# A change to a kernel

A Trainium2 kernel in Tile. Each change is traced through the code before it is run; then its result is given, and at the end why.

## The inputs

From the reference program:

~~~python
D_MODEL = 1024
BATCH = 1
SEQ = 1024
DEPTH = 2
DEC_BATCH = 8
DEC_SEQ = 1
PAST_LEN = 8192
PAGE_SIZE = 128
N_MIXERS = 2
N_CONV_LAYERS = (DEPTH + 1) // 2
N_RWKV_LAYERS = DEPTH // 2
N_META = 16
CONV_WIDTH = 31
CONV_BUF = CONV_WIDTH - 1
HEAD_SIZE = 64
N_HEADS = D_MODEL // HEAD_SIZE
D_FF = 4 * D_MODEL
DECAY_LORA = 64
AAA_LORA = 64
GATE_LORA = 128
RMS_EPS = 1e-6
LN_EPS = 1e-5
GN_EPS = 64e-5
L2_EPS = 1e-12
kernel_name = "hybrid_conformer_conv_rwkv7_step"
_drawn_inputs = setup_inputs
def setup_inputs(seed: int = 0) -> dict:
    key = jax.random.key(seed)
    ks = iter(jax.random.split(key, 64))
    D = D_MODEL
    NC = N_CONV_LAYERS
    NR = N_RWKV_LAYERS
    def nrm(shape, scale):
        return jax.random.normal(next(ks), shape, jnp.float32) * scale
    def uni(shape, lo, hi):
        return jax.random.uniform(next(ks), shape, jnp.float32, lo, hi)
    return {
        "x_prompt": nrm((BATCH, SEQ, D), 1.0),
        "x_sample": nrm((DEC_BATCH, DEC_SEQ, D), 1.0),
        "state_conv": nrm((NC, DEC_BATCH, CONV_BUF, D), 0.5),
        "state_shift": nrm((NR, DEC_BATCH, D), 1.0),
        "state_wkv": nrm((NR, DEC_BATCH, N_HEADS, HEAD_SIZE, HEAD_SIZE), 0.3),
        "meta_tokens": nrm((N_META, D), 1.0),
        "norm_mix": 1.0 + nrm((DEPTH, D), 0.05),
        "norm_mlp": 1.0 + nrm((DEPTH, D), 0.05),
        "norm_final": 1.0 + nrm((D,), 0.05),
        "conv_w_pw1": nrm((NC, D, 2 * D), D ** -0.5),
        "conv_b_pw1": nrm((NC, 2 * D), 0.02),
        "conv_w_dw": nrm((NC, CONV_WIDTH, D), CONV_WIDTH ** -0.5),
        "conv_b_dw": nrm((NC, D), 0.02),
        "conv_ln_g": 1.0 + nrm((NC, D), 0.05),
        "conv_ln_b": nrm((NC, D), 0.02),
        "conv_w_pw2": nrm((NC, D, D), D ** -0.5),
        "conv_b_pw2": nrm((NC, D), 0.02),
        "rwkv_x_mix": uni((NR, 6, D), 0.0, 1.0),
        "rwkv_w_r": nrm((NR, D, D), D ** -0.5),
        "rwkv_w_k": nrm((NR, D, D), D ** -0.5),
        "rwkv_w_v": nrm((NR, D, D), D ** -0.5),
        "rwkv_w_o": nrm((NR, D, D), D ** -0.5),
        "rwkv_w0": uni((NR, D), -3.0, 1.0),
        "rwkv_w1": nrm((NR, D, DECAY_LORA), 0.5 * D ** -0.5),
        "rwkv_w2": nrm((NR, DECAY_LORA, D), 0.5 * DECAY_LORA ** -0.5),
        "rwkv_a0": nrm((NR, D), 0.1),
        "rwkv_a1": nrm((NR, D, AAA_LORA), 0.5 * D ** -0.5),
        "rwkv_a2": nrm((NR, AAA_LORA, D), 0.5 * AAA_LORA ** -0.5),
        "rwkv_g1": nrm((NR, D, GATE_LORA), D ** -0.5),
        "rwkv_g2": nrm((NR, GATE_LORA, D), GATE_LORA ** -0.5),
        "rwkv_k_k": 0.85 + nrm((NR, D), 0.05),
        "rwkv_k_a": 1.0 + nrm((NR, D), 0.05),
        "rwkv_r_k": nrm((NR, N_HEADS, HEAD_SIZE), 0.1),
        "rwkv_gn_g": 1.0 + nrm((NR, D), 0.05),
        "rwkv_gn_b": nrm((NR, D), 0.02),
        "w_mlp_in": nrm((DEPTH, D, D_FF), D ** -0.5),
        "w_mlp_out": nrm((DEPTH, D_FF, D), D_FF ** -0.5),
    }
def setup_inputs(seed=0):
    import zlib
    import numpy as np
    out = dict(_drawn_inputs(seed))
    spreads = {}
    factors = {'conv_b_pw1': 2.681, 'conv_ln_b': 3.063, 'rwkv_gn_g': 3.55, 'rwkv_gn_b': 8.0}
    for name, (base, spread) in spreads.items():
        noise = np.random.default_rng([zlib.crc32(name.encode()), seed]).standard_normal(out[name].shape)
        drawn = base * np.exp(spread * noise) if base else spread * noise
        out[name] = __import__('jax').numpy.asarray(drawn.astype(out[name].dtype))
    for name, factor in factors.items():
        out[name] = (out[name] * factor).astype(out[name].dtype)
    return out
~~~

## The kernel

This version passes the check below. Parts that the changes do not touch are left out, as marked.

~~~python
from contextlib import ExitStack, nullcontext
from itertools import chain
import concourse.bass as bass
import concourse.tile as tile
from concourse import mybir
from concourse.masks import make_identity
F32 = mybir.dt.float32
F32R = mybir.dt.float32r
BF16 = mybir.dt.bfloat16
AF = mybir.ActivationFunctionType
ALU = mybir.AluOpType
AX = mybir.AxisListType
PSUM = bass.MemoryType.PSUM
P = 128
D = 1024
KT = D // P
# ... lines 17 to 24 left out
HS = 64
# ... lines 26 to 29 left out
N1 = 272
# ... lines 31 to 37 left out
L2_EPS = 1e-12
HALF = [slice(0, HS), slice(HS, P)]
def hybrid_step(tc, x_prompt, x_sample, state_conv, state_shift, state_wkv, meta_tokens,
# ... lines 41 to 50 left out
    with ctx:
        def pool(stack, name, bufs, **kw):
            return stack.enter_context(tc.tile_pool(name=name, bufs=bufs, reuse_waits="tile", **kw))
        consts = pool(ctx, "consts", 1)
        ident = consts.tile([P, P], F32, name="ident")
        make_identity(nc, ident)
# ... lines 57 to 59 left out
        for i, e in enumerate((RMS_EPS, LN_EPS, GN_EPS)):
            nc.vector.memset(eps_t[:, i:i + 1], e)
        nc.scalar.activation(eps_t[:, 3:4], eps_t[:, 0:1], AF.Sqrt)
# ... lines 63 to 107 left out
        def open_tmp(stack, nmax, tag, bufs=3, stats=True, **kw):
            cur["n"] = cur["wide"] = nmax
            cur["tmp"] = pool(stack, f"tmp{tag}", bufs, **kw)
            if stats:
                cur["stat"] = pool(stack, f"stat{tag}", 1, **kw)
        def stat(name, tag, bufs, w=None):
            return cur["stat"].tile([P, w or cur["n"]], F32, name=name, tag=tag, bufs=bufs)
        def open_weights(stack, raw_bufs, bufs, tag):
# ... lines 116 to 118 left out
            cur["bufs"] = bufs
        kept_place = tc.keep_in_program_order
        def split(hi, lo, src, eng_lo):
            nc.scalar.copy(hi, src)
            return eng_lo.tensor_sub(lo, src, hi.bitcast(F32))
# ... lines 124 to 128 left out
        def load_w(src, shape, name, eng_lo, tag="w", raw=None, keep=False):
# ... lines 130 to 132 left out
            nb = cur["bufs"][tag]
            hi = cur["wsp"].tile([P, 8 * P], F32R, name=f"{name}_hi", tag=tag + "h", bufs=nb)
            lo = cur["wsp"].tile([P, 8 * P], F32R, name=f"{name}_lo", tag=tag + "l", bufs=nb)
# ... lines 136 to 139 left out
            for c in range(0, a * b, step):
                cs = slice(c, min(c + step, a * b))
# ... lines 142 to 163 left out
        def dense(w, act, n, name, fill=None):
            ps = bank(f"ps_{name}")
            for k in range(KT):
                mm3(ps[:, :n], (w[0][:, k, :], w[1][:, k, :]), [tile_of(part, k)[:, :n] for part in act], k == 0, k == KT - 1)
# ... lines 168 to 172 left out
        def new_acts(pl, name, nmax):
            return [[pl.tile([P, nmax], F32R, name=f"{name}_{q}{k}", tag=f"act{q}{k}") for k in range(KT)] for q in "hl"]
# ... lines 175 to 179 left out
        def mean_parts(src, n, name, square, tag="acc"):
            accs = []
            for i, eng in enumerate((nc.gpsimd, nc.vector)):
                acc = stat(f"acc_{name}{i}", f"{tag}{i}", 1)
                ks = range(i, KT, 2)
                for j, k in enumerate(ks):
# ... lines 186 to 195 left out
        def mean_bcast(accs, n, name):
            ps = bank(f"st_{name}", "x")
            for i, acc in enumerate(accs):
                nc.tensor.matmul(ps[:, :n], ones_d, acc[:, :n], start=i == 0, stop=i == len(accs) - 1)
            return ps
        def square_sums(n, name, place, engs, own=False):
            out, first = [], []
            def add(k, src):
                sq = place(k)
                nc.scalar.activation(sq, src, AF.Square)
                i = k % len(engs)
                if k >= KT - 2:
                    out.append(sq)
                elif k < len(engs):
                    (out if own else first).append(sq)
                else:
                    a = b = out[i][:, :n] if i < len(out) else None
                    if a is None:
                        out.append(stat(f"acc_{name}{i}", f"acc{i}", 1))
                        a, b = out[i][:, :n], first[i]
                    engs[i].tensor_add(a, b, sq)
            return add, out
        def rstd_of(ps, n, eps_i, name, tag="rs", bufs=2):
            sd = stat(f"sd_{name}", "sd", 1)
            nc.scalar.activation(sd[:, :n], ps[:, :n], AF.Sqrt, bias=eps_t[:, eps_i:eps_i + 1])
            rs = stat(f"rs_{name}", tag, bufs)
            nc.vector.reciprocal(rs[:, :n], sd[:, :n])
            return rs
        def mlp_in(pl, hv, n, layer, name, sums):
# ... lines 225 to 232 left out
            for k in range(KT):
# ... lines 234 to 236 left out
                nc.vector.scalar_tensor_tensor(lo[:, :n], hv[:, k, :], g, hi[:, :n].bitcast(F32),
                                               op0=ALU.mult, op1=ALU.subtract)
# ... lines 239 to 248 left out
        def filler(points, *streams):
# ... lines 250 to 252 left out
            def fill():
                calls[0] += 1
                for i, (it, n) in enumerate(its):
# ... lines 256 to 264 left out
        def mlp(layer, groups, lag, eng_w, eng_h, fill=None, done=None):
# ... lines 266 to 275 left out
            def inp(j, w, group):
                gn, hv, n, ah, al, rs, hid_pool = group
                if j % 2 == 0:
                    hid[gn, j // 2] = [hid_pool.tile([P, 2, cur["wide"]], F32R, name=f"h{q}{layer}{gn}_{j}", tag=f"h{q}") for q in "hl"]
                hh, hl = hid[gn, j // 2]
                ps = dense(w, (ah, al), n, f"in{layer}_{j}_{gn}", fill)
                with tc.high_priority(offset=HR):
                    s = ps[:, :n]
                    nc.vector.scalar_tensor_tensor(s, s, 0.0, rs()[:, :n], op0=ALU.max, op1=ALU.mult)
                    nc.scalar.activation(s, s, AF.Square)
                    low = split(hh[:, j % 2, :n], hl[:, j % 2, :n], s, eng_h)
                    marks.setdefault(f"hl{gn}", []).append(low.ins)
            def out(b, i, w, group):
                gn, hv, n, ah, al, rs, hid_pool = group
                hh, hl = hid[gn, b]
                for m in range(4):
                    ps = bank(f"out{layer}_{b}_{gn}_{4 * i + m}")
                    for j in range(2):
                        mm3(ps[:, :n], [part[:, j, m * P:(m + 1) * P] for part in w], (hh[:, j, :n], hl[:, j, :n]), j == 0, j == 1)
# ... lines 295 to 299 left out
            def outs(b):
                for i, w in enumerate(load_out(b)):
# ... lines 302 to 328 left out
        with ExitStack() as l0:
# ... lines 330 to 346 left out
            def segments(g):
                c0, n = G0[g]
                out = []
                for c in range(0, n, P):
                    w = min(P, n - c)
                    a, b = c0 + c, c0 + c + w
                    parts = []
                    if a < META:
                        parts.append((0, meta_tokens[a:META, :]))
                    lo, hi = max(a, META), min(b, NP_TOK)
                    if hi > lo:
                        parts.append((lo - a, x_prompt[0, lo - META:hi - META, :]))
                    if b > NP_TOK:
                        parts.append((NP_TOK - a, x_sample.rearrange("b t d -> (b t) d")))
                    out.append((c, w, parts))
                return out
            def load_x(pl, g):
                tiles = []
                for i, (c, w, parts) in enumerate(segments(g)):
                    xt = pl.tile([P, D], F32, name=f"xt{g}_{i}", tag="xt")
                    for r0, src in parts:
                        nc.sync.dma_start(xt[r0:r0 + src.shape[0], :], src)
                    junk = pl.tile([P, D], BF16, name=f"xj{g}_{i}", tag="xj", bufs=1)
                    ss = stat(f"ss{g}_{i}", "ss", 4, 4)
                    nc.scalar.activation(junk[:w, :], xt[:w, :], AF.Square, accum_out=ss[:w, 0:1])
                    nc.scalar.activation(ss[:w, 1:2], ss[:w, 0:1], AF.Sqrt, scale=1.0 / D, bias=eps_t[:w, 0:1])
                    nc.vector.reciprocal(ss[:w, 2:3], ss[:w, 1:2])
# ... lines 374 to 378 left out
            def stage_vecs(i):
                st = cur["raw"].tile([P, D], F32, name=f"stg{i}", tag="raw")[:, :P]
                nc.gpsimd.memset(st, 0.0)
                for q, (name, ap) in enumerate(v for v in vecs if col[v[0]] // P == i):
# ... lines 383 to 385 left out
            def place_vecs(i, st):
                pt = bank("ptp")
                nc.tensor.transpose(pt[:, :P], st, ident)
                nc.vector.tensor_copy(pvec[:, i * P:(i + 1) * P], pt[:, :P])
            def load_dw():
# ... lines 391 to 393 left out
                for k in range(KT):
                    nc.tensor.transpose(pt[:, k * CW:(k + 1) * CW], wst[:, k * P:(k + 1) * P], ident[:CW, :CW])
                nc.vector.tensor_copy(wdw, pt[:, :KT * CW].rearrange("p (k w) -> p k w", k=KT))
            def transpose_x(g, ah, al, between=lambda: None):
# ... lines 398 to 401 left out
                for k in range(KT):
                    ps = bank(f"tx{g}_{k}")
                    for c, w, xt, ss in tiles:
                        nc.tensor.transpose(ps[:, c:c + w], xt[:w, k * P:(k + 1) * P], ident[:w, :w])
# ... lines 406 to 416 left out
                for c, w, xt, ss in tiles:
                    nc.vector.tensor_scalar(dg[:w, c:c + w], ident[:w, :w], ss[:w, 2:3], None, op0=ALU.mult)
                for k in range(KT):
# ... lines 420 to 424 left out
                    nc.vector.scalar_tensor_tensor(al[:, k, :n], ps[:, :n], gk, ah[:, k, :n].bitcast(F32),
                                                   op0=ALU.mult, op1=ALU.subtract)
# ... lines 427 to 430 left out
            def pw1(g, act, fill, ready=()):
                n, npr = G0[g][1], prompt_of(g)
                ws = chain(ready, chain.from_iterable(pw1_weights(g, m) for m in range(len(ready) // 2, KT)))
                for m in range(KT):
# ... lines 435 to 440 left out
                    nc.vector.scalar_tensor_tensor(u[g][:, m, CB:CB + npr], pa[:, :npr], vec("b_pw1", m),
                                                   sg[:, :npr], op0=ALU.add, op1=ALU.mult)
                    if g < 2:
                        nc.gpsimd.tensor_copy(u[g + 1][:, m, :CB], u[g][:, m, npr:npr + CB])
                    else:
                        nc.vector.scalar_tensor_tensor(udec[:, m, :], pa[:, npr:n], vec("b_pw1", m),
                                                       sg[:, npr:n], op0=ALU.add, op1=ALU.mult)
                    fill()
            def conv(g):
                n, ug = prompt_of(g), u[g]
                for pair in range(0, KT, 2):
                    ms = (pair, pair + 1)
                    acc = {m: psc.tile([P, 512], F32, name=f"cv{g}_{m}", tag="cv") for m in ms}
                    for j in range(CW):
                        for m in ms:
                            if j == 0:
                                nc.vector.tensor_scalar(acc[m][:, :n], ug[:, m, 0:n], wdw[:, m, 0:1], vec("b_dw", m),
                                                        op0=ALU.mult, op1=ALU.add)
                            else:
                                nc.vector.scalar_tensor_tensor(acc[m][:, :n], ug[:, m, j:j + n], wdw[:, m, j:j + 1],
                                                               acc[m][:, :n], op0=ALU.mult, op1=ALU.add)
# ... lines 462 to 471 left out
            def conv_dec(c, c_col):
                sd = [decp.tile([P, D], F32, name=f"sdec{i}", tag="st", bufs=2)[:4 * CB, :] for i in range(2)]
# ... lines 474 to 476 left out
                for m in range(KT):
                    win = decp.tile([P, DEC, CW], F32, name=f"win{m}", tag="win")
                    ps = bank(f"pw{m}", "x")
                    for i in range(2):
                        nc.tensor.transpose(ps[:, i * 4 * CB:(i + 1) * 4 * CB], sd[i][:, m * P:(m + 1) * P],
                                            ident[:4 * CB, :4 * CB])
                    nc.scalar.copy(win[:, :, :CB], ps[:, :DEC * CB].rearrange("p (b w) -> p b w", b=DEC))
                    nc.gpsimd.tensor_copy(win[:, :, CB:CW], udec[:, m, :].unsqueeze(2))
                    nc.vector.tensor_mul(win, win, wdw[:, m:m + 1, :].broadcast_to([P, DEC, CW]))
                    kept_place(nc.sync.dma_start(o_conv_sample[0, m, 0:CB - 1, :], state_conv[0, m, 1:CB, :]))
                    rd = decp.tile([P, DEC], F32, name=f"rd{m}", tag="rd")
                    nc.vector.tensor_reduce(rd, win, axis=AX.X, op=ALU.add)
                    nc.scalar.activation(c[:, m, c_col:c_col + DEC], rd, AF.Identity, bias=vec("b_dw", m))
                    yield 1
            def conv_states():
                st = decp.tile([P, D], F32, name="cst", tag="st", bufs=2)
                sdn = decp.tile([P, D], F32, name="csd", tag="st", bufs=2)
                last = prompt_of(2)
                for half in range(2):
                    ps = bank(f"pcs{half}", "x")
                    pd = bank(f"pcd{half}", "x")
                    for q in range(4):
                        m = half * 4 + q
                        nc.tensor.transpose(ps[:CB, q * P:(q + 1) * P], u[2][:, m, last:last + CB], ident)
                        nc.tensor.transpose(pd[:DEC, q * P:(q + 1) * P], udec[:, m, :], ident)
# ... lines 502 to 513 left out
            def ln_silu(g):
                n = G0[g][1]
                c = u[g][:, :, CB:]
                parts = mean_parts(c, n, f"mu{g}", False) if g else csum
                yield MW
                mu = mean_bcast(parts, n, f"mu{g}")
# ... lines 520 to 523 left out
                if g:
                    parts = mean_parts(c, n, f"va{g}", True)
                    yield MW
                    ps = mean_bcast(parts, n, f"va{g}")
# ... lines 528 to 537 left out
                for k in range(KT):
# ... lines 539 to 542 left out
                    split(ah[:, k, :n], al[:, k, :n], s[:, :n], nc.gpsimd)
                    yield 1
            def pw2(g, act, add):
                n = G0[g][1]
                for m in range(KT):
                    w = load_col(conv_w_pw2[0], m, f"p2{g}_{m}", nc.gpsimd)
                    ps = dense(w, act, n, f"o{g}_{m}")
                    nc.vector.scalar_tensor_tensor(h[g][:, m, :n], ps[:, :n], vec("b_pw2", m), h[g][:, m, :n],
                                                   op0=ALU.add, op1=ALU.add)
                    add(m, h[g][:, m, :n])
            def norm_out(g):
# ... lines 554 to 556 left out
                if g < 2:
                    add, parts = square_sums(n, f"d{g}", lambda k: u[g][:, k, :n], (nc.gpsimd,), True)
                else:
                    add, parts = square_sums(n, f"d{g}", lambda k: tt(f"sqd{k}", "t1")[:, :n], (nc.gpsimd, nc.vector))
                for k in range(KT):
                    add(k, hv[:, k, :])
                    yield MW / KT
                rs = mean_bcast(parts, n, f"d{g}")
                sd = stat(f"sd_d{g}", "sd", 1)
                nc.scalar.activation(sd[:, :n], rs[:, :n], AF.Sqrt, bias=eps_t[:, 0:1])
                yield 0.5
                nc.vector.reciprocal(rs[:, :n], sd[:, :n])
                yield 0.5
                for k in range(KT):
                    nc.vector.scalar_tensor_tensor(hv[:, k, :], hv[:, k, :], vec("norm_mix", KT + k), rs[:, :n],
                                                   op0=ALU.mult, op1=ALU.mult)
                    yield 1
                nc.sync.dma_start(d_hn[:, :, c0:c0 + n], hv)
            def post(g):
# ... lines 576 to 579 left out
                add, sums = square_sums(n, f"m0{g}", lambda k: u[g][:, k, :n], (nc.gpsimd, nc.vector), True)
                pw2(g, ln_act[g], add)
# ... lines 582 to 598 left out
            with ExitStack() as s:
# ... lines 600 to 636 left out
                for cs, j, src in ((HALF[0], 1, rwkv_w1[0]), (HALF[1], 4, rwkv_a1[0])):
# ... lines 638 to 642 left out
                for s_, t in enumerate((own, prev)):
# ... lines 644 to 646 left out
            for _ in rest:
                pass
            for g in range(3):
                post(g)
            for _ in norm_out(2):
                pass
        lm = ctx.enter_context(ExitStack())
        masks = pool(lm, "masks", 1)
        m_ar = masks.tile([P, 2 * HS], F32, name="m_ar")
        nc.gpsimd.memset(m_ar, 1.0)
        for i, op in enumerate((ALU.is_gt, ALU.is_ge)):
            v = m_ar[:HS, i * HS:(i + 1) * HS]
            nc.gpsimd.affine_select(out=v, in_=v, compare_op=op, fill=0.0, base=0, pattern=[[1, HS]], channel_multiplier=-1)
        nc.sync.dma_start(m_ar[HS:, :], m_ar[:HS, :])
        def block_ind(w, name, view):
            nb = P // w
            t = masks.tile([P, nb], F32, name=name)
            nc.gpsimd.memset(t, 1.0)
            nc.gpsimd.affine_select(out=t, in_=t, compare_op=ALU.is_ge, fill=0.0, base=0, pattern=[[-w, nb]], channel_multiplier=1)
            nc.gpsimd.affine_select(out=t, in_=t, compare_op=ALU.is_ge, fill=0.0, base=w - 1, pattern=[[w, nb]], channel_multiplier=-1)
            v = view(t)
            q = masks.tile([P, v.shape[1]], F32, name=name + "q")
            nc.vector.tensor_reduce(q, v, axis=AX.X, op=ALU.add)
            return q
        par32 = block_ind(32, "par32", lambda t: t.rearrange("p (b q) -> p q b", q=2))
        nmask = masks.tile([P, 32], F32, name="nmask")
        with tc.issue_after(marks["hl2"][14]):
            nc.vector.tensor_scalar(nmask, m_ar[:, :32], par32[:, 0:1], None, op0=ALU.mult)
        nc.vector.scalar_tensor_tensor(nmask, m_ar[:, 32:HS], par32[:, 1:2], nmask, op0=ALU.mult, op1=ALU.add)
        hsum = masks.tile([P, P], F32, name="hsum")
        nc.vector.memset(hsum, 0.0)
        for sl in HALF:
            nc.vector.memset(hsum[sl, sl], 1.0)
        cur["raw"] = pool(lm, "wrawd", 5)
        cur["mm"] = pool(lm, "psum1", 4, space=PSUM)
        cur["x"] = pool(lm, "psx1", 1, space=PSUM)
        cur["w"] = pool(lm, "psw", 3, space=PSUM)
        lw = ctx.enter_context(ExitStack())
        wn = pool(ctx, "wn", 1, side="right")
# ... lines 686 to 702 stand in the diff
        hvec = lambda b, p: half[:, (b == "a0") * KT + p:(b == "a0") * KT + p + 1]
        wc = masks.tile([P, KT, NCH], F32, name="wc")
        ddec = masks.tile([P, KT, 6, DEC], F32, name="ddec")
        negs = masks.tile([P, 2 * KT], F32, name="negs")
        for i, b in enumerate(("k_k", "k_a")):
            nc.vector.tensor_scalar(negs[:, i * KT:(i + 1) * KT], pvec[:, col[b]:col[b] + KT], -1.0, None, op0=ALU.mult)
        nvec = lambda b, p: negs[:, (b == "k_a") * KT + p:(b == "k_a") * KT + p + 1]
        omka = masks.tile([P, KT], F32, name="omka")
        nc.vector.tensor_scalar(omka, pvec[:, col["k_a"]:col["k_a"] + KT], -1.0, 1.0, op0=ALU.mult, op1=ALU.add)
        hnp = pool(ld, "hnp", 1)
        mixp = pool(ld, "mixp", 24)
        wide = pool(ld, "wided", 4)
        lorap = pool(ld, "lorap", 1)
        pr = pool(ld, "pr", 1)
        lwa = lorap.tile([P, N1], F32, name="lwa")
        def second(parts, name):
            raw = lorap.tile([P, D], F32, name=name)
            for rows, src in parts:
                nc.sync.dma_start(raw[rows], src)
            return blocks_of(raw)
        wg2 = second([(slice(0, P), rwkv_g2[0])], "wg2")
        wa2 = second([(HALF[0], rwkv_w2[0]), (HALF[1], rwkv_a2[0])], "wa2")
        prep, norm, kept, scans, decayed = {}, {}, {}, {}, {}
        sst = cur["raw"].tile([P, D], F32, name="sst", tag="raw")
        nc.scalar.dma_start(sst[:DEC, :], state_shift[0])
        sps = masks.tile([P, KT, DEC], F32, name="sps")
        def shift_in():
            pv = bank("pss", "x")
            for k in range(KT):
                nc.tensor.transpose(pv[:, k * DEC:(k + 1) * DEC], sst[:DEC, k * P:(k + 1) * P], ident[:DEC, :DEC])
            nc.scalar.copy(sps.rearrange("p k b -> p (k b)"), pv[:, :KT * DEC])
        def shift_out(hx, npr):
            so = cur["raw"].tile([P, D], F32, name="so", tag="raw")
            for half in range(2):
                pv = bank(f"pso{half}")
                for q in range(4):
                    nc.tensor.transpose(pv[:DEC + 1, q * P:(q + 1) * P], hx[:, half * 4 + q, npr:npr + DEC + 1], ident)
                nc.scalar.copy(so[:DEC + 1, half * 512:(half + 1) * 512], pv[:DEC + 1, :])
            nc.scalar.dma_start(o_shift_prompt[0], so[0:1, :])
            nc.scalar.dma_start(o_shift_sample[0], so[1:DEC + 1, :])
        def prepare(g):
            c0, n = G1[g]
            npr = min(c0 + n, NP_TOK) - c0
            nm = lambda s, *a: f"{s}{g}" + "".join(f"_{x}" for x in a)
            hx = hnp.tile([P, KT, 1 + N1], F32, name=nm("hx"), tag="hx")
# ... lines 748 to 753 left out
            xx = hnp.tile([P, KT, N1], F32, name=nm("xx"), tag="xx")
            for k in range(KT):
                with tc.issue_after(decayed[g - 1] if g else marks["hl2"][k + 5]):
                    (nc.gpsimd if k % 3 == 2 else nc.vector).tensor_sub(xx[:, k, :npr], hx[:, k, 0:npr], hx[:, k, 1:1 + npr])
                yield
            if npr < n:
                with tc.issue_after(decayed[g - 1]):
                    nc.vector.tensor_sub(xx[:, :, npr:n], sps, hx[:, :, 1 + npr:1 + n])
            def mix(i, k):
                t = mixp.tile([P, N1], F32, name=nm("mx", i, k), tag="mx")
                with nullcontext() if g else tc.issue_after(marks["out2"][2 * (k - KT) + 1 if i == 2 else -1]):
                    nc.vector.scalar_tensor_tensor(t[:, :n], xx[:, k, :n], vec("x_mix", i * KT + k), hx[:, k, 1:1 + n],
                                                   op0=ALU.mult, op1=ALU.add)
                return t[:, :n]
            prep[g] = mix, hx
        def blocks_used():
            for p in range(KT):
                yield "k", 0, p
            for g in range(4):
                for p in range(KT):
                    yield "r", g, p
                    yield "v", g, p
                    if g < 3:
                        for kp in keys_of(p):
                            yield "k", g + 1, kp
        def keys_of(p):
            return [p - 1] * (p > 0) + [p] * (p == KT - 1)
        w_of = {"r": rwkv_w_r[0], "k": rwkv_w_k[0], "v": rwkv_w_v[0]}
        wrkv = col_stream([(w_of[s], p, f"w{s}{g}_{p}") for s, g, p in blocks_used()], 4)
        def proj(w, act, n, name, fill=None):
            ps = bank(f"p{name}")
            for k in range(KT):
                nc.tensor.matmul(ps[:, :n], w[:, k, :], act[k], start=k == 0, stop=k == KT - 1)
                if fill and k in (2, 5):
                    fill()
            return ps
        def keys(g, fill):
            c0, n = G1[g]
            nm = lambda s, *a: f"{s}{g}" + "".join(f"_{x}" for x in a)
            mix = prep[g][0]
            act = [mix(2, k) for k in range(KT)]
# ... lines 795 to 801 stand in the diff
                k_ = kept[g, p] = pr.tile([P, N1], F32, name=nm("st", p), tag="st", bufs=KT + 1)
                nc.scalar.copy(k_[:, :n], ps[:, :n])
                sq = pr.tile([P, N1], F32, name=nm("sq", p), tag="rk", bufs=2)
                nc.scalar.activation(sq[:, :n], ps[:, :n], AF.Square, scale=vec("k_k", p))
# ... lines 806 to 818 stand in the diff
            npr = min(c0 + n, NP_TOK) - c0
            a0 = META if g == 0 else 0
            ch0, ncg = CHUNKS[g]
            nm = lambda s, *a: f"{s}{g}" + "".join(f"_{x}" for x in a)
            smask = hnp.tile([P, N1], F32, name=nm("smask"), tag="smask")
            nc.gpsimd.memset(smask, 1.0)
            nc.gpsimd.memset(smask[:, 0:1], 0.0)
            nc.gpsimd.memset(smask[:, a0:a0 + ncg * HS].rearrange("p (c t) -> p c t", t=HS)[:, :, 0:1], 0.0)
            if npr < n:
                nc.gpsimd.memset(smask[:, npr:n], 0.0)
            mix, hx = prep.pop(g)
            def mixed(i):
                return [mix(i, k) for k in range(KT)]
            HK = KT // 2
            def narrow_w(name, srcs):
                out = []
                for q, src in enumerate(srcs):
                    raw = wide.tile([P, 4 * P], F32, name=nm(name, q) + "_raw", tag="wide")
                    v = raw.rearrange("p (a b) -> p a b", a=4)
                    nc.sync.dma_start(v, src)
                    out.append(v)
                return out
            def narrow(ws, name):
                ps = bank(nm("p", name))[:, :n]
                for k in range(KT):
                    w, j = ws[k // 2], k % 2 * 2
                    nc.tensor.matmul(ps, w[:, j, :], hx[:, k, 1:1 + n], start=k == 0, stop=False)
                    nc.tensor.matmul(ps[:, :npr], w[:, j + 1, :], hx[:, k, :npr], start=False, stop=k == KT - 1 and npr == n)
                    if npr < n:
                        nc.tensor.matmul(ps[:, npr:], w[:, j + 1, :], sps[:, k], start=False, stop=k == KT - 1)
                return ps
            gate_w = lambda: narrow_w("g", [rwkv_g1[0].rearrange("(k p) c -> p k c", p=P)[:, q * HK:(q + 1) * HK] for q in range(2)])
            rate_w = lambda: narrow_w("wa", [d_lr[:, 2 * q:2 * q + 2].rearrange("p k s c -> p (k s) c") for q in range(HK)])
            lg = lorap.tile([P, N1], F32, name=nm("lg"), tag="lg")
            def decay_rate(ws):
                ps = narrow(ws, "wa")
                nc.scalar.activation(lwa[HALF[0], :n], ps[HALF[0]], AF.Tanh)
                nc.scalar.copy(lwa[HALF[1], :n], ps[HALF[1]])
            def gate(ws):
                ps = bank(nm("p", "g"))[:, :n]
# ... lines 859 to 862 left out
            def lora2(w, p, act, name):
                ps = bank(nm("l2", name))
                nc.tensor.matmul(ps[:, :n], w[:, p, :], act[:, :n], start=True, stop=True)
                return ps
            def t_(name, p, tag=None, bufs=1):
                return pr.tile([P, N1], F32, name=nm(name, p), tag=tag or name, bufs=bufs)
            segs = [(slice(ch0, ch0 + ncg), a0, ncg, HS, 0)]
            if g == 0:
                segs.append((slice(0, 1), 0, 1, META, 4))
# ... lines 872 to 884 left out
            def finish(p, rk, ab, vv):
                def trace():
# ... lines 887 to 893 left out
                    pv_ = bank(nm("vt", p))
                    vt = pr.tile([P, 2, P], F32, name=nm("vt", p), tag="vt")
                    pieces = [(i, a0 + i * P, P) for i in range(ncg // 2)] + ([(2, 0, META)] if g == 0 else [])
                    for i, c1, w in pieces:
                        nc.tensor.transpose(pv_[:w, i * P:(i + 1) * P], vv[:, c1:c1 + w], ident)
                    fs_ = slice(p * P, (p + 1) * P)
                    nc.scalar.copy(vt[:, :2].rearrange("p i x -> p (i x)"), pv_[:, :2 * P])
                    nc.scalar.dma_start(d_v[ch0 * HS:(ch0 + ncg) * HS, fs_].rearrange("(i t) x -> t i x", t=P), vt[:, :2])
                    if g == 0:
                        vm = pr.tile([P, 1, P], F32, name=nm("vm", p), tag="vm")
                        nc.scalar.copy(vm[:META, 0], pv_[:META, 2 * P:3 * P])
                        nc.scalar.dma_start(d_v[:META, fs_], vm[:META, 0])
                    n32 = pr.tile([P, 5, 32], F32, name=nm("n32", p), tag="n32")
                    if g == 0:
                        nc.gpsimd.memset(n32[:, 4], 0.0)
                    pn_ = bank(nm("nn", p))
                    for c in range(ncg):
                        for q in range(2):
                            for j in range(2):
                                o, js = 64 * q + 32 * j, slice(32 * j, 32 * j + 32)
                                nc.tensor.matmul(pn_[o:o + 32, c * 32:(c + 1) * 32], ab[HALF[q], c, 2, js], ab[HALF[q], c, 0, js],
                                                 start=True, stop=True, tile_position=(64 * q, o))
                    nc.vector.tensor_mul(n32[:, :ncg], pn_[:, :ncg * 32].rearrange("p (c t) -> p c t", t=32),
                                         nmask.unsqueeze(1).broadcast_to([P, ncg, 32]))
                    if g == 0:
                        pm = bank(nm("nm", p))
                        tok = [slice(64 * q, 64 * q + META) for q in range(2)]
                        for q, o in enumerate(tok):
                            nc.tensor.matmul(pm[o, :META], ab[HALF[q], 4, 2, :META], ab[HALF[q], 4, 0, :META],
                                             start=True, stop=True, tile_position=(64 * q, 64 * q))
# ... lines 924 to 928 left out
                    pb = bank(nm("pk", p))
# ... lines 930 to 935 left out
            for p in range(KT):
                both()
                ps = proj(next(wrkv), act, n, nm("r", p), both if p else first)
                rk2 = pr.tile([P, 2, N1], F32, name=nm("rk2", p), tag="rk2", bufs=2)
# ... lines 940 to 953 left out
                wa = pr.tile([P, 3, N1], F32, name=nm("wa", p), tag="wa", bufs=2)
                nav, am, cum = (wa[:, i, :] for i in range(3))
                pls = [bank(nm("l2", f"{b}{p}")) for b in "wa"]
                for i, pl in enumerate(pls):
                    nc.tensor.matmul(pl[:, :n], wa2[HALF[i], p, :], lwa[HALF[i], :n], start=True, stop=True, tile_position=(HS * i, 0))
# ... lines 959 to 961 left out
                ps = proj(next(wrkv), act_v, n, nm("v", p), both)
# ... lines 963 to 968 left out
                pb = bank(nm("pb", p))
                spread(pb[:, :n], norm[g], p)
                nc.vector.scalar_tensor_tensor(nkk[:, :n], kp[:, :n], nvec("k_k", p), pb[:, :n], op0=ALU.mult, op1=ALU.mult)
                scan = nc.vector.tensor_tensor_scan(cum[:, :n], smask[:, :n], cum[:, :n], 0.0, op0=ALU.mult, op1=ALU.add)
# ... lines 973 to 975 left out
                ex = pr.tile([P, 5, HS + 1], F32, name=nm("ex", p), tag="ex")
# ... lines 977 to 990 left out
                nc.vector.scalar_tensor_tensor(rk[:, :n], rp[:, :n], vec("r_k", p), km[:, :n], op0=ALU.mult, op1=ALU.mult)
                ab = pr.tile([P, 5, 4, HS], F32, name=nm("ab", p), tag="ab", bufs=2)
                for s in segs:
# ... lines 994 to 998 left out
                    keyed = nc.vector.tensor_mul(out(2), two(wa[:, :2, :]), cols(em, s).unsqueeze(2).broadcast_to([P, s[2], 2, s[3]]))
                decayed.setdefault(g, keyed.ins)
                if npr < n:
                    for i, src in enumerate((ex[:, 4, 1:1 + DEC], km[:, npr:n], nkk[:, npr:n], bb[:, npr:n])):
# ... lines 1003 to 1022 left out
        for q in range(2):
            nc.gpsimd.memset(st["sv"][HALF[q], :, q, :], 0.0)
        xas = [wk.tile([P, KT, 2, P], F32, name=f"xa{i}") for i in range(2)]
        for t in xas:
            for q in range(2):
                nc.gpsimd.memset(t[HALF[1 - q], :, q, HS:], 0.0)
        def inverses(c, n):
# ... lines 1030 to 1041 left out
            for j in range(top - 2, 0, -1):
# ... lines 1043 to 1045 left out
                with tc.issue_after(scans[group]) if j == top - 2 else nullcontext():
                    nc.vector.tensor_mul(o, ni[:, :j, j:j + 1].broadcast_to([B, j, wd]), ni[:, j:j + 1, j + 1:top].broadcast_to([B, j, wd]))
# ... lines 1048 to 1056 left out
        w_ = lambda shape, name, c, tag=None, bufs=1: wk.tile(shape, F32, name=f"{name}{c}", tag=tag or name, bufs=bufs)
        n_ = lambda shape, name, c, tag=None, bufs=1: wn.tile(shape, F32, name=f"{name}{c}", tag=tag or name, bufs=bufs)
        kv = lambda t: t.rearrange("p (k v) -> p k v", k=KT)
        flat = lambda t: t.rearrange("p k t -> p (k t)")
        Q = [slice(32 * i, 32 * i + 32) for i in range(4)]
        chunks = {}
        def front(c):
            xa = xas[c % 2]
            for q in range(2):
                nc.sync.dma_start(xa[HALF[q], :, q, :], d_ab[c, HALF[q], :, 0, :])
            bk = w_([P, KT, P], "bk", c)
            nc.sync.dma_start(bk[HALF[0]], d_ab[c, HALF[0], :, 1, :])
            for i in range(2):
                nc.sync.dma_start(bk[HALF[1], :, i * HS:(i + 1) * HS], d_ab[c, HALF[1], :, 1, (1 - i) * HS:(2 - i) * HS])
            nr, no = w_([P, KT, 2, HS], "nr", c, bufs=2), w_([P, KT, 32], "no", c)
            p32 = w_([P, KT, 32], "p32", c, bufs=2)
# ... lines 1073 to 1076 left out
            mask = lambda x: m_ar[:, x].unsqueeze(1).broadcast_to([P, 4, HS])
            for j in range(0, KT, 4):
                ps = [bank(f"A{c}{j}{q}", "w") for q in range(2)]
                for i in range(4):
                    for q in range(2):
                        nc.tensor.matmul(ps[q][:, i * P:(i + 1) * P], bk[HALF[q], j + i, :], xa[HALF[q], j + i, q, :],
                                         start=True, stop=True, tile_position=(64 * q, 0))
                pv = [t.rearrange("p (i x) -> p i x", x=P) for t in ps]
                js = slice(j, j + 4)
                for q in range(2):
                    nc.scalar.copy(no[Q[2 * q], js, :], pv[q][Q[2 * q], :, 32:64])
                for q in range(2):
                    r_k = HALF[1 - q]
                    nc.vector.tensor_mul(xa[r_k, js, q, :HS], pv[q][r_k, :, :HS], mask(slice(0, HS))[r_k])
                for q in range(2):
                    nc.vector.tensor_mul(nr[:, js, q, :], pv[q][:, :, HS:], mask(slice(HS, P)))
# ... lines 1093 to 1104 left out
        def values(c):
            if c < NCH and c <= st["inv"] and c not in landed:
                landed.add(c)
                src = d_v[c * HS:(c + 1) * HS, :].rearrange("t (k q v) -> q t k v", q=2, v=HS)
                for t in (st["sv"], st["uv"]):
                    for q in range(2):
                        (nc.sync if c else nc.gpsimd).dma_start(t[HALF[1 - q], :, q, :], src[q])
        def chunk(c):
# ... lines 1113 to 1120 left out
            def quads(name, pairs, lhs, rhs):
                ps = bank(f"{name}{c}", "w")
                for p in range(KT):
                    for i, o in pairs:
                        nc.tensor.matmul(ps[Q[o], p * 32:(p + 1) * 32], lhs(i, p), rhs(i, p), start=True, stop=True,
                                         tile_position=(32 * i, 32 * o))
# ... lines 1127 to 1133 left out
            for j in range(2):
                nc.vector.tensor_scalar(p64[:, :, 32 * j:32 * j + 32], p32, par32[:, j:j + 1], None, op0=ALU.mult)
            bkt = w_([P, KT, P], "bkt", c)
            for h in range(2):
                ps = bank(f"bT{c}{h}", "w")
                for i in range(4):
                    nc.tensor.transpose(ps[:, i * P:(i + 1) * P], bk[:, h * 4 + i, :], ident)
# ... lines 1141 to 1143 left out
            for p in range(KT):
                for q in range(2):
                    nc.tensor.matmul(ps[HALF[q], p * HS:(p + 1) * HS], xa[:, p, q, :HS], sv[:, p, q, :], start=True, stop=True)
# ... lines 1147 to 1150 left out
            for q in range(2):
                nc.gpsimd.tensor_mul(sw[HALF[q]], sv[HALF[q], :, q, :], wend[HALF[q]].broadcast_to([HS, KT, HS]))
# ... lines 1153 to 1158 left out
            for p in range(KT):
                for q in range(2):
                    nc.tensor.matmul(ps[HALF[q], p * HS:(p + 1) * HS], p64[HALF[q], p, :], w1[HALF[q], p, :], start=True, stop=True)
            nc.vector.tensor_copy(uv[HALF[0], :, 0, :], kv(ps)[HALF[0]])
            nc.scalar.copy(uv[HALF[1], :, 1, :], kv(ps)[HALF[1]])
# ... lines 1164 to 1169 left out
            for p in range(KT):
                for q in range(2):
                    nc.tensor.matmul(ps[HALF[q], p * HS:(p + 1) * HS], bkt[:, p, HALF[q]], uv[:, p, q, :], start=True, stop=True)
            if c > 0:
                py = bank(f"Y{c}", "w")
                heads = [(p, q) for p0 in range(0, KT, 2) for q in range(2) for p in (p0, p0 + 1)]
                out = lambda p, q: py[HALF[p % 2], (p // 2 * 2 + q) * HS:(p // 2 * 2 + q + 1) * HS]
                for i, (p, q) in enumerate(heads):
                    nc.tensor.matmul(out(p, q), xa[:, p, q, HS:], sv[:, p, q, :], start=i < 2, stop=False)
                for i, (p, q) in enumerate(heads):
                    nc.tensor.matmul(out(p, q), nr[:, p, q, :], uv[:, p, q, :], start=False, stop=i >= 2 * KT - 2)
                ys[c] = n_([P, KT * HS], "ey", c, bufs=3)
# ... lines 1182 to 1184 left out
            nc.vector.tensor_mul(fs, kv(ps), wend.broadcast_to([P, KT, HS]))
            if c + 1 < NCH:
                for q in range(2):
                    nc.vector.tensor_add(sv[HALF[q], :, q, :], fs[HALF[q]], sw[HALF[q]])
            else:
# ... lines 1190 to 1193 left out
                for p in range(KT):
                    for q in range(2):
                        nc.tensor.matmul(pt[HALF[q], p * HS:(p + 1) * HS], fs[HALF[q], p, :], ident[HALF[q], HALF[q]],
# ... lines 1197 to 1228 left out
        def decode_step():
            with ExitStack() as s:
                dk = pool(s, "dk", 1)
                for q in range(4):
                    pt = bank(f"pdd{q}", "x")
                    for i in range(2):
                        nc.tensor.transpose(pt[:6 * DEC, i * P:(i + 1) * P],
                                            ddec[:, 2 * q + i].rearrange("p i b -> p (i b)"), ident)
# ... lines 1237 to 1249 left out
                for hv in range(HS // HV):
                    vs = slice(hv * HV, (hv + 1) * HV)
                    S = rows(dk.tile([P, HV * HS], F32, name=f"Sdec{hv}", tag="S", bufs=2))
                    t4 = rows(bank(f"t4{hv}", "x")[:, :HV * HS])
                    nc.sync.dma_start(S, s_in[:, vs, :])
                    overv = lambda i: dq[:, i:i + 1, :].broadcast_to([P, HV, HS])
                    overk = lambda t: t.unsqueeze(2).broadcast_to([P, HV, HS])
                    nc.vector.tensor_mul(t4, S, overv(2))
                    nc.vector.tensor_reduce(sa[:, vs], t4, axis=AX.X, op=ALU.add)
# ... lines 1259 to 1264 left out
                    nc.vector.tensor_reduce(yd[:, vs], t4, axis=AX.X, op=ALU.add)
# ... lines 1266 to 1269 left out
        def norm_gate():
            KH = KT // 2
            fm = lambda t, n: t[:, :KH * n].rearrange("p (k t) -> p k t", k=KH)
            def stats(y, n, name):
                yv = y[:n].rearrange("t (h v) -> t h v", v=HS)
                ms = n_([P, 2, KT], "ems", name)
                sq = n_([P, KT * HS], "eq", name)
                over = lambda j: ms[:n, j].unsqueeze(2).broadcast_to([n, KT, HS])
                nc.vector.tensor_reduce(ms[:n, 0], yv, axis=AX.X, op=ALU.add)
                nc.vector.scalar_tensor_tensor(yv, over(0), -1.0 / HS, yv, op0=ALU.mult, op1=ALU.add)
                yield 1
                kept_place(nc.scalar.activation(sq[:n], y[:n], AF.Square))
                yield 1
                kept_place(nc.vector.tensor_reduce(ms[:n, 1], sq[:n].rearrange("t (h v) -> t h v", v=HS), axis=AX.X, op=ALU.add))
                yield 1
                kept_place(nc.scalar.activation(ms[:n, 1], ms[:n, 1], AF.Sqrt, scale=1.0 / HS, bias=eps_t[:n, 2:3]))
                yield 1
                kept_place(nc.vector.reciprocal(ms[:n, 1], ms[:n, 1]))
                nc.vector.tensor_mul(yv, yv, over(1))
            def load_rest(hf, lo, n):
                two = [n_([P, KH * P], tag, f"{lo}_{hf}", bufs=b) for tag, b in (("ebv", 1), ("egt", 2))]
# ... lines 1291 to 1305 left out
            for c in range(1, NCH, 2):
# ... lines 1307 to 1311 left out
                for hf in range(2):
# ... lines 1313 to 1319 left out
                    for j in range(2):
                        for i in range(2):
                            nc.tensor.transpose(to[:, j, :, i, :], ys[c + i][:, (2 * hf + j) * P:(2 * hf + j + 1) * P], ident)
# ... lines 1323 to 1327 left out
            y8 = [n_([P, KT * HS], "ey", f"d{hf}", bufs=3) for hf in range(2)]
# ... lines 1329 to 1334 left out
            for hf in range(2):
# ... lines 1336 to 1339 left out
                for k in range(KH):
                    nc.tensor.transpose(pt[:, k * DEC:(k + 1) * DEC], y8[hf][:DEC, k * P:(k + 1) * P], ident[:DEC, :DEC])
# ... lines 1342 to 1375 left out
        with ExitStack() as l1:
# ... lines 1377 to 1382 left out
            hl = {}
            NGA, FA, FB, INV = 180, 1.5, 40, 24
            def load_h(g, residp, wide):
                lo, n = G2[g]
                hl[g] = residp.tile([P, KT, wide], F32, name=f"h1_{g}", tag="h")
                nc.sync.dma_start(hl[g][:, :, :n], d_h[:, :, lo:lo + n])
            def mixer_out(g, actp, fill, add):
                lo, n = G2[g]
                h1 = hl[g]
# ... lines 1392 to 1394 left out
                for p in range(0, KT, per):
# ... lines 1396 to 1401 left out
                    for i in range(some):
                        low = split(z[0][p + i][:, :n], z[1][p + i][:, :n], v[:, i], nc.vector)
                scans.setdefault(4, low.ins)
                ws.append(block(1))
                for m in range(KT):
# ... lines 1407 to 1410 left out
                    add(m, h1[:, m, :n])
                    fill()
            def final(g):
                lo, n = G2[g]
                hv = hl[g][:, :, :n]
                accs = mean_parts(hv, n, f"f{g}", True, "facc")
                yield 3
                for k in range(KT):
                    if k % 2:
                        nc.scalar.activation(hv[:, k, :], hv[:, k, :], AF.Copy, scale=vec("norm_final", k))
                    else:
                        nc.vector.tensor_scalar(hv[:, k, :], hv[:, k, :], vec("norm_final", k), None, op0=ALU.mult)
# ... lines 1423 to 1426 left out
                for j, i in enumerate(starts):
                    w = min(P, n - i)
                    for q, acc in enumerate(accs):
# ... lines 1430 to 1432 left out
                for w, js in ((P, slice(0, whole)), (n % P, slice(whole, len(starts)))):
                    if js.stop > js.start:
                        nc.scalar.activation(ss[:w, js], ps[:w, js], AF.Sqrt, bias=eps_t[:w, 0:1])
                        nc.vector.reciprocal(ss[:w, js], ss[:w, js])
                yield 2
                for j, i in enumerate(starts):
# ... lines 1439 to 1442 left out
                    for hf in range(2):
                        pt = bank(f"pf{g}{i}{hf}", "w" if g < 2 or hf else "mm")
                        for q in range(4):
                            nc.tensor.transpose(pt[:w, q * P:(q + 1) * P], hv[:, hf * 4 + q, i:i + w], ident)
                        cs = slice(hf * 512, (hf + 1) * 512)
                        if hf:
                            nc.scalar.activation(ot[:w, cs], pt[:w, :], AF.Copy, scale=ss[:w, j:j + 1])
                        else:
                            nc.vector.tensor_scalar(ot[:w, cs], pt[:w, :], ss[:w, j:j + 1], None, op0=ALU.mult)
# ... lines 1452 to 1462 left out
            def sums_of(g):
                n = G2[g][1]
                return square_sums(n, f"m1{g}", lambda k: cur["tmp"].tile([P, cur["n"]], F32, name=f"sq{g}_{k}", tag="t2")[:, :n],
                                   (nc.gpsimd, nc.vector))
            def group(g, actp, hidp, sums):
                n = G2[g][1]
                hv = hl[g][:, :, :n]
# ... lines 1470 to 1484 left out
            add, sums = sums_of(0)
            with in_order():
                load_h(0, residp, cur["wide"])
                mixer_out(0, actp, fill, add)
# ... lines 1489 to 1494 left out
            add, sums = sums_of(1)
            with in_order():
                mixer_out(1, actp, lambda: None, add)
            g1 = group(1, actp, hidp, sums)
            fill, rest = filler(2 * KT + MLP2_POINTS, ([ranked(FN, final(0))], FB))
            add, sums = sums_of(2)
            with in_order():
                mixer_out(2, actp2, fill, add)
# ... lines 1503 to 1520 left out
def kernel(**inputs):
# ... lines 1522 to 1530 left out
    for i, (shape, dtype) in enumerate(_OUTS):
# ... lines 1532 to 1537 left out
~~~

## The check

Each version is built for the chip and then run in the instruction-level simulator with its race detector on. The run must end, and the outputs must be finite and agree with the reference within bounds. A version can fail by a data race, a semaphore race, a deadlock, NaN or inf, wrong values, a read of memory that it has not written, or a refusal by the build. The simulator fills memory that was never written with NaN and refuses most reads of bytes that still belong to an earlier tile. Tile gives a tile its slot at its first write; tiles of one tag take their slots in the order in which the code first writes them, while other ready work may be reordered; a deadlock over slots is found when the kernel is built.

## Change 1, to the kernel above

~~~diff
--- before.py
+++ after.py
@@ -686,17 +686,26 @@
         wk = pool(lw, "wk", 1, side="right")
         ld = ctx.enter_context(ExitStack())
         open_tmp(ld, N1, "1", 3, side="right")
-        PB = [2 * p for p in range(KT)]
-        hsel = masks.tile([P, PB[-1] + P], F32, name="hsel")
+        NQ, NH = N1 // 4, 2 * KT
+        hsel = masks.tile([P, 4 * KT + 2 * (KT - 1)], F32, name="hsel")
         nc.vector.memset(hsel, 0.0)
         for q in range(2):
-            nc.vector.memset(hsel[HALF[q], PB[-1] + q:PB[-1] + q + 1], 1.0)
-        head_sel = lambda p: hsel[:, PB[-1] - PB[p]:PB[-1] - PB[p] + P]
-        hspread = masks.tile([P, KT, 2, HS], F32R, name="hspread")
-        nc.vector.tensor_copy(hspread.rearrange("p k q i -> p (k q) i"), ident[:, :2 * KT].unsqueeze(2).broadcast_to([P, 2 * KT, HS]))
+            for e in range(2):
+                o = 2 * (KT - 1) + NH * e + q
+                nc.vector.memset(hsel[HALF[q], o:o + 1], 1.0)
+        head_sel = lambda p: hsel[:, 2 * (KT - 1 - p):2 * (KT - 1 - p) + 2 * NH]
+        row = masks.tile([P, 32], F32, name="row")
+        r_head, r_of, r_quarter, r_part = row[:, :NH], row[:, 16:24], row[:, 24:28], row[:, 28:30]
+        nc.vector.tensor_reduce(r_head, ident.rearrange("p (i h) -> p h i", h=NH), axis=AX.X, op=ALU.add)
+        nc.vector.tensor_reduce(r_of, ident.rearrange("p (i h) -> p i h", h=NH), axis=AX.X, op=ALU.add)
+        nc.vector.tensor_reduce(r_quarter, r_of.rearrange("p (j e) -> p j e", e=2), axis=AX.X, op=ALU.add)
+        nc.vector.tensor_reduce(r_part, r_of.rearrange("p (j e) -> p e j", e=2), axis=AX.X, op=ALU.add)
+        r_lo, r_sign = row[:, 29:30], row[:, 30:31]
+        nc.vector.tensor_sub(r_sign, row[:, 28:29], r_lo)
+        hspread = masks.tile([P, NH, HS], F32R, name="hspread")
+        nc.vector.tensor_copy(hspread, r_head.unsqueeze(2).broadcast_to([P, NH, HS]))
         def spread(ps, r, p):
-            for i, part in enumerate(r):
-                nc.tensor.matmul(ps, hspread[:, p].rearrange("p q i -> p (q i)"), part, start=i == 0, stop=i == 1)
+            nc.tensor.matmul(ps, hspread[:, 2 * p:2 * p + 2].rearrange("p q i -> p (q i)"), r, start=True, stop=True)
         half = masks.tile([P, 2 * KT], F32, name="half")
         for i, b in enumerate(("w0", "a0")):
             nc.vector.tensor_scalar(half[:, i * KT:(i + 1) * KT], pvec[:, col[b]:col[b] + KT], 0.5, None, op0=ALU.mult)
@@ -795,7 +804,12 @@
             pn = bank(nm("pn"), "x")
             add_pn = lambda: None
             def to_pn(p, sq):
-                return lambda: nc.tensor.matmul(pn[:, :n], head_sel(p), sq[:, :n], start=p == 0, stop=p == KT - 1)
+                def add():
+                    for j in range(4):
+                        ts = slice(NQ * j, min(NQ * (j + 1), n))
+                        nc.tensor.matmul(pn[32 * j:32 * j + 32, :ts.stop - ts.start], head_sel(p), sq[:, ts],
+                                         start=p == 0, stop=p == KT - 1, tile_position=(0, 32 * j))
+                return add
             for p in range(KT):
                 yield
                 ps = proj(next(wrkv), act, n, nm("k", p), fill)
@@ -806,13 +820,18 @@
                 add_pn()
                 add_pn = to_pn(p, sq)
             yield
-            r16 = lorap.tile([P, N1], F32, name=nm("r16"), tag="lf")
-            r16p = norm[g] = [lorap.tile([P, N1], F32R, name=nm("r16" + q), tag="r16" + q, bufs=2)[:, :n] for q in "hl"]
+            r16, low = (lorap.tile([P, NQ], F32, name=nm("r16" + q), tag="lf", bufs=2) for q in "fl")
+            high = lorap.tile([P, NQ], F32R, name=nm("r16h"), tag="lh")
+            parts = norm[g] = lorap.tile([P, 4, NQ], F32R, name=nm("r16"), tag="r16", bufs=2)
+            norm[g] = parts.rearrange("p j t -> p (j t)")[:, :n]
             add_pn()
-            nc.vector.tensor_scalar(r16[:, :n], pn[:, :n], L2_EPS * L2_EPS, None, op0=ALU.max)
-            nc.scalar.activation(r16[:, :n], r16[:, :n], AF.Sqrt)
-            nc.vector.reciprocal(r16[:, :n], r16[:, :n])
-            split(*r16p, r16[:, :n], nc.vector)
+            nc.vector.tensor_scalar(r16, pn[:, :NQ], L2_EPS * L2_EPS, None, op0=ALU.max)
+            nc.scalar.activation(r16, r16, AF.Sqrt)
+            nc.vector.reciprocal(r16, r16)
+            nc.vector.tensor_copy(high, r16)
+            nc.vector.tensor_scalar(low, high.bitcast(F32), r_sign, None, op0=ALU.mult)
+            nc.vector.scalar_tensor_tensor(r16, r16, r_lo, low, op0=ALU.mult, op1=ALU.add)
+            nc.vector.tensor_mul(parts, r16.unsqueeze(1).broadcast_to([P, 4, NQ]), r_quarter.unsqueeze(2).broadcast_to([P, 4, NQ]))
         carry = {"tail": lambda: None}
         def mixer_in(g, tick):
             c0, n = G1[g]
~~~

### Trace

1. Hunks in order.
- Hunk 1 (pool `masks`): `hsel` goes from [128, 142] to [128, 46] with four ones per column set, and `head_sel` is 32 columns wide. New tile `row` [128, 32] holds `r_head`, `r_of`, `r_quarter`, `r_part`, `r_lo` and `r_sign`. `hspread` becomes [128, 16, 64] F32R, and `spread` is one matmul.
- Hunk 2 (`keys`, PSUM bank `pn`, tag "x"): one matmul per p becomes four column-tiled matmuls. `NQ` = 272 // 4 = 68 and `NH` = 16.
- Hunk 3 (pool `lorap`): `r16` and `low` share tag "lf" with bufs=2, `high` has tag "lh", and `parts` [128, 4, 68] has tag "r16" with bufs=2. The read of `pn` changes from `[:, :n]` to `[:, :NQ]`.

2. `hsel` indices. `o = 14 + 16e + q` gives 14 and 30 on partitions 0-63, and 15 and 31 on partitions 64-127. `head_sel(p)` starts at column 14 − 2p and spans 32 columns: p=0 is 14..46, p=3 is 8..40, p=7 is 0..32, all inside the 46 columns. The ones fall at local columns 2p+q and 16+2p+q, so head 2p+q lands on rows h and 16+h of each 32-row tile. The `memset(hsel, 0.0)` covers the tile first.

3. `row`. For partition p = 16i + h:
- `r_head[p,h]` = (p % 16 == h), in columns 0..16.
- `r_of[p,i]` = (p // 16 == i), in columns 16..24.
- `r_quarter[p,j]` = (p // 32 == j), in columns 24..28.
- `r_part[p,e]` = ((p // 16) % 2 == e), in columns 28..30.
- `r_lo` is column 29, the e=1 part, and `r_sign` is column 30, +1 for e=0 and −1 for e=1.

Column 31 is never written, and no slice reads it. All these are VectorE fp32 operations in SBUF starting at partition 0, with dependencies tracked on the tile.

4. Arithmetic of hunk 3. `low = high * r_sign`, then `r16 = r16 * r_lo + low`. Rows with e=0 hold `high`, and rows with e=1 hold `r16 − high`. `parts[p, j, t]` keeps row p's value only for j = p // 32. `spread` contracts over all 128 rows with `r_head`, so column 68j + t receives high + (r − high) of head 2p+q. The slice `hspread[:, 2p:2p+2]` puts head 2p on outputs 0-63 and head 2p+1 on outputs 64-127, matching the old layout. The values agree wherever `pn` is written.

5. Can the four groups in one bank clear each other's written-bits? Tile j writes partitions 32j..32j+32 with M=32, so each group owns one quadrant. The Trainium skill, "PSUM — Partial Sum Buffer", states that a first matmul clears bits only on the quadrants it writes, and that different column tiles may share a bank. `tile_position=(0, 32 * j)` has row 0 for operands starting at partition 0, and its column equals the output's start partition. All four use the same row tile, so this suspicion is closed by `pn[32 * j:32 * j + 32, ...]`.

6. Slots. `r16` and `low` are live together in the `scalar_tensor_tensor`, and "lf" has two slots for them. The next group's pair waits for the `tensor_mul` into `parts`, which needs nothing from that group. `parts` keeps the bufs=2 that the old pair had. Other users of tag "lf", if any, are left out. Space shrinks overall: two tags of 2 × 1088 B become one, and `row` adds 128 B.

7. What is n per group? The line defining `G1` is left out, so the widths come from printed lines. The columns total 16 meta + 1024 prompt + 8 decode = 1048, over `for g in range(4)`. `finish` uses `vt[:, :2]` with `ncg // 2` pieces of 128, and `n32` has 4 chunk slots plus one for meta, so a group holds 4 chunks of 64 = 256 prompt tokens. With `a0 = META if g == 0`, group 0 has 16 + 256 = 272 = `N1`. Groups 1 and 2 have 256, and group 3 has 256 + 8 = 264 through the `npr < n` branch. The sum 272 + 256 + 256 + 264 = 1048 agrees. Independently, 4 × 272 = 1088 exceeds 1048, so some group must be narrower than 272.

8. Does the write cover the read? The write width is `ts.stop - ts.start` with `ts = slice(NQ * j, min(NQ * (j + 1), n))`.
- g=0, n=272: widths 68, 68, 68, 68, which is full cover.
- g=1 and g=2, n=256: widths 68, 68, 68, and 256 − 204 = 52.
- g=3, n=264: the last width is 60.

The read is `tensor_scalar(r16, pn[:, :NQ], ...)`, over all 128 partitions × 68 columns. For g=1, partitions 96-127 × columns 52..67 are read, yet no matmul of `pn1` writes them. No memset of `pn` stands between `pn = bank(nm("pn"), "x")` and the read. The removed code wrote and read the same `[:, :n]` on all 128 rows, so this gap is new.

9. Who owns those bytes? Pool `psx1` has one buffer, so every "x" bank of this phase takes the same slot, assuming `bank` (left out) draws from it by its second argument. `pn0` wrote partitions 96-127 × columns 0..67 in that slot during `keys(0)`. In `keys(1)` columns 52..67 of that quadrant therefore still hold data of `pn0` or of another "x" tile in between. The simulator refuses most reads of bytes that belong to an earlier tile, and the run stops at this VectorE instruction in group 1.

10. Would the stale values matter if the read were allowed? They reach `parts[96:128, 3, 52:68]`, flat columns 256..271, which `[:, :n]` cuts off. For j < 3 they are multiplied by `r_quarter` = 0 into flat columns 68j + 52.., which are inside n. Finite stale data gives 0 there and the results would be right. Never-written NaN would survive the multiply by zero unless the `max` removes it. The refusal at the read comes before either case.

11. Remaining operands. The matmul in hunk 2 is fp32 × fp32 with at most 68 columns. `spread` is F32R × F32R with n ≤ 272, within one bank and even. `tensor_copy` into F32R `high` has the same form as the `hspread` copy. The Trainium skill does not say whether VectorE `tensor_mul` into F32R or a column-tiled fp32 matmul is restricted, so a refusal at build stays a small open risk. The removed `split` carried only tile dependencies, which Tile forms anew for `high`, `low` and `parts`. The VectorE read of `pn` is ordered after the matmuls by the same tracking.

12. Weighing. No race, slot cycle or wrong value follows from the printed lines for group 0. The read `pn[:, :NQ]` in group 1 covers 32 × 16 elements that tile `pn1` never writes, on every schedule. A build refusal would come earlier but has no printed line behind it. The forecast is a refused read of another tile's PSUM bytes in `keys(1)`.

Verdict before the run: it reads memory that it has not written, or goes out of bounds (chance of passing: 6 in 100).

### Result

The version read memory that it had not written, or went out of bounds.

~~~text
RuntimeError: Attempt to read data for psum tensor pn1_12780 (id: 671) accessed memory that's potentially conflicting with
  - pn0_12411 (line 163, 
~~~

## Trying a fix

Step 8 found this: `pn1` of the message is the read `pn[:, :NQ]` in group 1, and `pn0` is the previous owner of its unwritten 32 × 16 corner. The message is cut after "line 163". A quarter width of n // 4 makes writes and read equal.

~~~diff
--- before.py
+++ after.py
@@ -687,5 +687,5 @@
         ld = ctx.enter_context(ExitStack())
         open_tmp(ld, N1, "1", 3, side="right")
-        NQ, NH = N1 // 4, 2 * KT
+        NH = 2 * KT
         hsel = masks.tile([P, 4 * KT + 2 * (KT - 1)], F32, name="hsel")
         nc.vector.memset(hsel, 0.0)
@@ -802,4 +802,5 @@
             mix = prep[g][0]
             act = [mix(2, k) for k in range(KT)]
+            NQ = n // 4
             pn = bank(nm("pn"), "x")
             add_pn = lambda: None
~~~

Widths become 68, 64, 64 and 66, so all four quadrants are written over exactly the columns read, and the flattened `parts` has n columns. No instruction or slot is added, and no tile grows. The group widths are inferred, since `G1` is left out; one not divisible by 4 would fail on a shape. A later fault hidden behind group 1 is possible, such as a slot wait or the F32R product, but nothing printed points to one. Chance of passing: 88 in 100.

The patched version passed the check.

The pass confirms that with `NQ = n // 4` the quarters written and read agree in all four groups; the patched version was not run on a chip. It cures the fault, adds no order, and gives up no part of the change. The same line closes group 3's smaller gap. The widths 68, 64, 64 and 66 rest on the left-out `G1`; the pass fits them but does not print them. No run tested a hunk alone.

## Why change 1 failed

The deciding rule is the check's: it refuses most reads of bytes that still belong to an earlier tile, this VectorE read among them, even where the values read are later multiplied by zero or cut off. Before the change, the matmul and the read both covered `pn[:, :n]`, which protected these lines at any n.

Likely only the checker objects (not run). The Trainium skill, "PSUM — Partial Sum Buffer", says unwritten bytes keep their old data. Here that data is finite and is either multiplied by `r_quarter` = 0 or cut off by `[:, :n]`.

The trace in hindsight. Step 8 decided it by setting the write width against `pn[:, :NQ]`, and step 9 held on the earlier owner of the bytes, though it left open "`pn0` or of another "x" tile" and assumed how the left-out `bank` picks its pool.

Step 7 inferred the widths 272, 256, 256 and 264 because `G1` is left out. The refusal fits a narrower group 1 but gives no width.

Step 11's doubts about the build are settled for this check: the failing run reached the simulator, and the patched version keeps the column-tiled fp32 matmul and the `tensor_mul` into F32R. The trace named no second fault, and the run of the patched version showed none.

To carry over. When a change splits a per-group width n into fixed-size pieces clipped with `min(..., n)`, compare what each piece writes with what the later read takes from it, for every group. A VectorE read wider than the write is refused whether an earlier tile's bytes lie in the gap or the gap was never written and holds NaN.
